# A change to a kernel

A Trainium2 kernel in Tile for eight cores. Each change is traced through the code before it is run; then its result is given, and at the end why.

## The inputs

From the reference program:

~~~python
D_MODEL = 1024
BATCH = 1
SEQ = 1024
DEPTH = 1
HEAD_DIM = 64
N_Q_HEADS = 8
N_KV_HEADS = 2
Q_PER_KV = N_Q_HEADS // N_KV_HEADS
ATTN_WIDTH = N_Q_HEADS * HEAD_DIM
KV_WIDTH = N_KV_HEADS * HEAD_DIM
WINDOW = 128
BLOCK = 128
N_BUCKETS = 32
MAX_DISTANCE = 128
SSM_HEAD_DIM = 64
SSM_HEADS = 8
SSM_GROUPS = 2
HEADS_PER_GROUP = SSM_HEADS // SSM_GROUPS
SSM_WIDTH = SSM_HEADS * SSM_HEAD_DIM
D_STATE = 128
CONV_K = 4
CHUNK = 128
XBC_WIDTH = SSM_WIDTH + 2 * SSM_GROUPS * D_STATE
MIX_WIDTH = ATTN_WIDTH + SSM_WIDTH
IN_WIDTH = ATTN_WIDTH + 2 * KV_WIDTH + SSM_WIDTH + XBC_WIDTH + SSM_HEADS
D_FF = -(-8 * D_MODEL // (3 * 256)) * 256
EPS = 1e-6
kernel_name = "hymba_swa_sink_ssd_adaln_block"
_first_inputs = setup_float32
_narrow_inputs = setup_float32
~~~

The reference program's inputs, by name, type and shape, before any split over the cores:

~~~text
x: bfloat16 [1, 1024, 1024]
c: bfloat16 [1, 1024]
ada_w: bfloat16 [1, 1024, 6144]
ada_b: bfloat16 [1, 6144]
norm1: bfloat16 [1, 1024]
w_in: bfloat16 [1, 1024, 2312]
conv_w: bfloat16 [1, 4, 1024]
conv_b: bfloat16 [1, 1024]
dt_bias: bfloat16 [1, 8]
A_log: bfloat16 [1, 8]
D_skip: bfloat16 [1, 8]
sinks: bfloat16 [1, 8]
attn_out_norm: bfloat16 [1, 512]
ssm_out_norm: bfloat16 [1, 512]
w_o: bfloat16 [1, 1024, 1024]
norm2: bfloat16 [1, 1024]
w_gate_up: bfloat16 [1, 1024, 5632]
w_down: bfloat16 [1, 2816, 1024]
rel_bias: bfloat16 [32, 8]
final_norm: bfloat16 [1024]
~~~

## The kernel

This version passes the check below. Parts that the changes do not touch are left out, as marked.

~~~python
from contextlib import ExitStack
import ml_dtypes
import numpy as np
from concourse import bass, mybir
from concourse.libnrt import (
    TRN2_NUM_CORES_PER_NODE as NODE,
    PhysicalAddress,
    get_dma_mask_from_physical,
    logical_to_physical_core_id,
)
I32 = mybir.dt.int32
BF, F16, F32 = mybir.dt.bfloat16, mybir.dt.float16, mybir.dt.float32
F = mybir.ActivationFunctionType
A = mybir.AluOpType
# ... lines 15 to 35 left out
def _consts():
    bf = ml_dtypes.bfloat16
    mats = np.zeros((128, 512), np.float32)
# ... lines 39 to 50 left out
    flags = np.zeros((8, 128, 16), np.float32)
    for r in range(8):
        p = r // 2
        row = np.zeros(16, np.float32)
        row[0] = NEG if p == 0 else 0.0
        row[1] = 0.0 if p == 0 else 1.0
# ... lines 57 to 60 left out
        flags[r] = row
# ... lines 62 to 80 left out
def kernel(tc, ins, outs):
    nc = tc.nc
    V, S, G, T = nc.vector, nc.scalar, nc.gpsimd, nc.tensor
    mats_np, oh_np, flags_np, blk_np = _consts()
    mats_d = nc.inline_tensor(mats_np, name="mats_const")
    oh_d = nc.inline_tensor(oh_np, name="onehot_const")
# ... lines 87 to 89 left out
    ins = {k: v[:] for k, v in ins.items()}
    EXPLN, TANH, SILU = "natural_log_exp_and_others", "exp_and_others", "silu_and_others"
    ET = mybir.EngineType
    es = ExitStack()
    with es:
# ... lines 95 to 97 left out
        dp = es.enter_context(tc.tile_pool(name="dp", bufs=1, space=bass.MemoryType.DRAM))
        def ps(shape, dt=F32, name="ps"):
            return pp.tile(shape, dt, name=name, tag="b")
        def ct(shape, dt, name, tag=None):
            return cp.tile(shape, dt, name=name, tag=tag or name)
# ... lines 103 to 116 left out
        rx2 = ct([128, 2, 1024], BF, "rx2")
        gath = ct([128, 2, 3, 1024], BF, "gath")
        cc = es.enter_context(
            tc.collective(
                replica_groups=[list(range(8))],
                shared_outs=[ag1[:], ag2[:], agA[:], agD[:], agT[:], rx[:], rx2[:], gath[:]],
# ... lines 123 to 125 left out
        es.enter_context(tc.manual_schedule(engines={ET.PE, ET.Activation, ET.DVE, ET.Pool}))
        sems = list(cc.sems)
        sem = sems.pop
        ada = ct([128, 6144], BF, "ada")
        c_in = ct([128, 1], BF, "c_in")
# ... lines 131 to 140 stand in the diff
                after(d, queue[-depth])
            if gate is not None:
                after(d, gate)
            queue.append(d)
        pid = nc.sync.partition_id()
        par = pid % 2
# ... lines 147 to 156 stand in the diff
        ld(xt[:, 0, :], ins["x"][0, bass.ds((p0 * 256 + 896) % 1024, 128), :], 8)
        ld(mats[:, 0:128], mats_d[:, 0:128], 8)
        prA = ct([64, 128], BF, "prA")
# ... lines 160 to 166 stand in the diff
        G.dma_start(out=prB[8:16, :], in_=cwb)
        ident = mats[:, 0:128]
        triu = mats[:, 128:256]
        anti = mats[:, 256:384]
        slow = mats[:, 384:512]
        kz = ct([128, 2, 384], F16, "kz")
# ... lines 173 to 186 left out
        def rstd_v(dst, ms):
# ... lines 188 to 193 left out
            for o in (y, dst):
                V.tensor_tensor(t, y, y, A.mult)
                V.tensor_tensor(t, t, w, A.mult)
                V.tensor_scalar(t, t, -0.5, 1.5, A.mult, A.add)
                V.tensor_tensor(o, y, t, A.mult)
        ce = ct([128, 1], F32, "ce")
        cond = ct([128, 1], F16, "cond")
        S.activation(ce[:], c_in[:], F.Exp, scale=-1.0)
        V.tensor_scalar(ce[:], ce[:], 1.0, None, A.add)
        V.reciprocal(ce[:], ce[:])
        V.tensor_tensor(cond[:], ce[:], c_in[:], A.mult)
        kzf = kz[:].rearrange("p e f -> p (e f)")
        def warm(n):
# ... lines 207 to 238 stand in the diff
        ld(flags[:], flags_d[bass.ds(pid, 1), :, :].rearrange("o p f -> (o p) f"), 5)
        ld(wz[:, :, 256:260], win[:, :, bass.ds(par * 4 + 2304, 4)], 5)
        ld(wx[:, :, 0:256], win[:, :, bass.ds(par * 256 + 1280, 256)], 4)
        ld(wx[:, :, 256:384], win[:, :, bass.ds(par * 128 + 1792, 128)], 3)
        ld(wx[:, :, 384:512], win[:, :, bass.ds(par * 128 + 2048, 128)], 3)
        ld(ada[:, 2048:4096], ins["ada_w"][0, :, 2048:4096], 3)
        ld(wv[:], win[:, :, bass.ds(par * 64 + 640, 64)], 3)
        ld(ada[:, 4096:6144], ins["ada_w"][0, :, 4096:6144], 3)
        ld(wz[:, :, 0:256], win[:, :, bass.ds(par * 256 + 768, 256)], 3)
        blk = ct([8, 2, 512], BF, "blk")
# ... lines 249 to 282 stand in the diff
        rs = ct([128, 3], F32, "rs")
        def square_v(dst, src, acc):
            V.tensor_tensor_reduce(dst, src, src, 1.0 / 1024, 0.0, A.mult, A.add, acc)
# ... lines 286 to 295 stand in the diff
            V.tensor_scalar(dgx[:, t, :], ident, rs[:, t : t + 1], None, A.mult)
        cbr = ct([1, 512], BF, "cbr")
        G.dma_start(out=cbr[:, 0:256], in_=ins["conv_b"][:, bass.ds(gpar * 256, 256)])
        cbv = ins["conv_b"].rearrange("o (s f) -> o s f", f=256)
        G.dma_start(
            out=cbr[:, 256:512].rearrange("o (s f) -> o s f", s=2), in_=cbv[:, 2:4, bass.ds(gpar * 128, 128)]
        )
        id16 = ct([128, 128], F16, "id16")
# ... lines 304 to 312 stand in the diff
        pxt = []
        for k in range(8):
            p_ = ps([128, 384], name="pxt")
            for t in (1, 2, 0):
                o = t * 128
                T.matmul(p_[:, o : o + 128], xt[:, t, k * 128 : k * 128 + 128], dgx[:, t, :], start=True, stop=True)
            pxt.append(p_)
        V.tensor_reduce(mod[:, 0:16], ag1[:].rearrange("p r j -> p j r"), AX, A.add)
        V.tensor_tensor(mod[:, 0:16], mod[:, 0:16], pc[:, 0:16], A.add)
        V.scalar_tensor_tensor(a1[:], mod[:, 8:16], 1.0, pc[:, 48:56], A.add, A.mult)
        for k in range(8):
            if k % 2 == 0:
# ... lines 325 to 335 stand in the diff
            return ap.rearrange("p (j r) -> p j r", r=4)
        def b64(ap, n=4):
            return ap.unsqueeze(2).to_broadcast([128, n, 64])
        def hv(ap):
            return ap.rearrange("p (r d) -> p r d", d=64)
        qT = ct([128, 2, 256], F16, "qT")
# ... lines 342 to 347 stand in the diff
                for k in range(8):
                    T.matmul(
                        pq[u][:],
                        wq[:, k, u * 128 : u * 128 + 128],
                        hT[:, k, 128 + j * 128 : 256 + j * 128],
# ... lines 353 to 361 stand in the diff
        bias0 = ct([128, 4, 128], BF, "bias0")
        V.tensor_scalar(bias0[:], bias[:, :, 0:128], flags[:, 0:1], None, A.add)
        xbT = ct([128, 4, 264], F16, "xbT")
        def xproj(u, e):
            px = ps([128, 259], name="px")
            for k in range(8):
                T.matmul(px[:], wx[:, k, u * 128 : u * 128 + 128], hT[:, k, 125:384], start=k == 0, stop=k == 7)
            if e is S:
# ... lines 370 to 377 stand in the diff
        V.tensor_copy(hb[:], phb[:])
        dtb, alg, dsk, snk = (hb[:, 4 * n : 4 * n + 4] for n in range(4))
        pdt = ps([128, 8], name="pdt")
        for j in range(2):
            for k in range(8):
                T.matmul(
                    pdt[:, 4 * j : 4 * j + 4],
                    hT[:, k, 128 + j * 128 : 256 + j * 128],
# ... lines 386 to 400 left out
        dt_ = ct([128, 8], F32, "dt_")
# ... lines 402 to 405 left out
        def decay_ops(j):
            for r in range(4):
                G.tensor_scalar(lts_t[:, j, r, :], slow, dtA[:, 4 * j + r : 4 * j + r + 1], None, A.mult)
        xcT = ct([128, 4, 256], BF, "xcT")
        def conv(u):
            pcv = ps([128, 256], name="pcv")
            T.matmul(pcv[:], cb16[:, u * 128 : u * 128 + 128], ones16[:], start=True, stop=False)
            for k in (3, 2, 1, 0):
                T.matmul(pcv[:], diag[:, 4 * k + u, :], xbT[:, u, k : k + 256], start=False, stop=k == 0)
            th = wk.tile([128, 256], F32, name="th", tag="c")
            S.activation(th[:], pcv[:], F.Tanh)
            V.scalar_tensor_tensor(xcT[:, u, :], th[:], 1.0, pcv[:], A.add, A.mult)
        ya = ct([128, 2, 256], F16, "ya")
        ssA = ct([128, 2], F32, "ssA")
        at = [{}, {}]
        def scores(j):
# ... lines 422 to 426 left out
            for u in range(2):
                p_ = ps([128, 2, 256], name="pscore")
# ... lines 429 to 443 left out
        def rowmax(j):
            a = at[j]
            for u in range(2):
                V.tensor_reduce(a["mx"][:, 2 * u : 2 * u + 2], a["s"][u][:], AX, A.max)
            V.tensor_tensor(a["mx"][:], a["mx"][:], snk, A.max)
            V.tensor_tensor(a["esk"][:], snk, a["mx"][:], A.subtract)
            V.tensor_scalar(a["mx"][:], a["mx"][:], -1.0, None, A.mult)
        def probs(j, h0=0, h1=4):
            a = at[j]
            if h0 == 0:
                a["P"] = wk.tile([128, 4, 256], F16, name="Pm", tag="a")
            for h in range(h0, h1):
                S.activation(
                    a["P"][:, h, :],
                    a["s"][h // 2][:, h % 2, :],
                    F.Exp,
                    bias=a["mx"][:, h : h + 1],
                    accum_out=a["rsum"][:, h : h + 1],
                )
            if h1 == 4:
                S.activation(a["esk"][:], a["esk"][:], F.Exp)
        def ptrans(j):
            a = at[j]
            ppt = ps([128, 4, 128], F16, "ppt")
            ppt2 = ps([128, 4, 128], F16, "ppt")
            for h in range(4):
                for s_ in range(2):
# ... lines 471 to 478 stand in the diff
        def pvalue(j):
            a = at[j]
            po = ps([128, 4, 64], name="po")
            for h in range(4):
                for s_ in range(2):
                    T.matmul(po[:, h, :], a["PT"][:, 2 * h + s_, :], vt[:, j + s_, :], start=s_ == 0, stop=s_ == 1)
            V.tensor_tensor(hv(ya[:, j, :]), po[:], b64(a["rsum"][:]), A.mult)
            sj = wk.tile([128, 256], BF, name="sj")
            S.activation(sj[:], ya[:, j, :], F.Square, scale=512 ** -0.5, accum_out=ssA[:, j : j + 1])
            s_ = sem()
            n_ = cc.remote_dma_broadcast_einops(agA[:, j, :], ssA[:, j : j + 1], remote_sem=s_, repeat="R p f -> S p (R f)")
            cc.wait_inc(s_, n_, acquire=[agA[:, j, :]])
        def mod2_send():
            pm2 = ps([128, 32], name="pm2")
            for j in range(32):
                T.matmul(pm2[:, j : j + 1], ada[:, 2048 + j * 128 : 2176 + j * 128], cond[:], start=True, stop=True)
            m2 = ct([128, 32], F32, "m2")
            V.tensor_copy(m2[:], pm2[:])
            s_ = sem()
            n2 = cc.remote_dma_broadcast_einops(ag2[:], m2[:], remote_sem=s_, repeat="R p f -> S p R f")
            cc.wait_inc(s_, n2, acquire=[ag2[:]])
        g16 = ct([128, 32], F16, "g16")
        def mod2_recv():
            red = ct([128, 4, 32], F32, "red")
            G.tensor_tensor(red[:], ag2[:, 0:4, :], ag2[:, 4:8, :], A.add)
            G.tensor_tensor(red[:, 0:2, :], red[:, 0:2, :], red[:, 2:4, :], A.add)
            G.tensor_tensor(red[:, 0, :], red[:, 0, :], red[:, 1, :], A.add)
            G.tensor_tensor(mod[:, 16:48], red[:, 0, :], pc[:, 16:48], A.add)
            G.tensor_copy(g16[:, 0:8], mod[:, 16:24])
            G.tensor_scalar(red[:, 1, 0:8], mod[:, 32:40], 1.0, None, A.add)
            G.tensor_tensor(g16[:, 16:24], red[:, 1, 0:8], pc[:, 56:64], A.mult)
            G.tensor_copy(g16[:, 24:32], mod[:, 24:32])
            G.tensor_copy(g16[:, 8:16], mod[:, 40:48])
        sh8 = ct([8, 128], F16, "sh8")
        def shift_rows():
# ... lines 514 to 520 stand in the diff
                    c_ = n * 8 + hf * 4 + j
                    T.matmul(
                        pg[:, j * 128 : j * 128 + 128],
                        g16[:, c_ : c_ + 1].to_broadcast([128, 128]),
                        id16[:],
# ... lines 526 to 532 stand in the diff
        flat2 = lambda ap: ap.rearrange("p j f -> p (j f)")
        zs = ct([128, 2, 256], F32, "zs")
        Ez = ct([128, 2, 256], F32, "Ez")
        def zproj(j):
# ... lines 537 to 558 stand in the diff
            V.tensor_tensor(W[:, j], at[j]["L"][:], cbm[:].unsqueeze(1).to_broadcast([128, 4, 128]), A.mult)
        def ssd_y(j):
            py = ps([128, 256], name="py")
            for r in range(4):
                o = slice(r * 64, r * 64 + 64)
                T.matmul(py[:, o], W[:, j, r, :], xdt[:, j, o], start=True, stop=False)
                T.matmul(py[:, o], dI[:, r, :], xr[:, j, o], start=False, stop=True)
            V.tensor_tensor(yd[:, j, :], py[:], zs[:, j, :], A.mult)
# ... lines 567 to 570 left out
        def carry_weights():
            G.tensor_tensor(De[:], agDq[:, 0:3, bass.ds(gpar, 1), :].rearrange("p q g f -> p q (g f)"), fl4(2), A.mult)
            G.tensor_tensor(De[:], De[:], fl4(5), A.add)
            G.tensor_copy(wts[:, 0], fl4(2))
            G.tensor_tensor(wts[:, 0, 1, :], wts[:, 0, 1, :], De[:, 2, :], A.mult)
            G.tensor_tensor(De[:, 1, :], De[:, 1, :], De[:, 2, :], A.mult)
            G.tensor_tensor(wts[:, 0, 0, :], wts[:, 0, 0, :], De[:, 1, :], A.mult)
            G.tensor_tensor(wts[:, 1], wts[:, 0], cd[:, 0, :].unsqueeze(1).to_broadcast([128, 3, 4]), A.mult)
        yT = ct([128, 2, 4, 128], BF, "yT")
        agTq = agT[:].rearrange("p (q g) f -> p q g f", g=2)
        def carry(j):
            m_ = mst[:, j].rearrange("p q (r d) -> p q r d", d=64)
            src = agTq[:, 0:3, bass.ds(vpar, 1), :].rearrange("p q g (r d) -> p q (g r) d", d=64)
            V.tensor_tensor(m_, src, wts[:, j].unsqueeze(3).to_broadcast([128, 3, 4, 64]), A.mult)
        def state_out(j):
            cs = slice(j * 128, j * 128 + 128)
            pyo = ps([128, 256], name="pyo")
            at[j]["pyo"] = pyo
            if j:
# ... lines 590 to 611 stand in the diff
            pt2 = ps([128, 2, 128], name="pty")
# ... lines 613 to 621 stand in the diff
                p_ = ps([128, 512], name="pw")
                for f in (2, 3, 0, 1):
                    T.matmul(p_[:], yT[:, j, f, :], wo[:, f, o], start=f == 2, stop=f == 1)
                V.tensor_tensor(tx[:, j, o], p_[:], gb[:, 0, o], A.mult)
        def swap(dst, src, cuts):
            ss_ = [sem() for _ in cuts]
            for r, route, incoming in _arms(tc, [ET.Pool]):
                to = route(r ^ 1)
                for s_, (a, b) in zip(ss_, cuts):
                    cc.remote_dma(dst[:, a:b], src[:, a:b], remote_sem=s_, **to)
# ... lines 632 to 637 stand in the diff
        CUTS = [(0, 512), (512, 768), (768, 1024)]
        def resid(j, d, a, b, cuts=HALVES):
            for n, (lo, hi) in enumerate(cuts):
                p_ = ps([128, 512], name="pw")
                d[j, n] = p_[:, 0 : hi - lo]
                T.matmul(d[j, n], ident, a[:, lo:hi], start=True, stop=False)
                T.matmul(d[j, n], ident, b[:, lo:hi], start=False, stop=False)
        def shift_start(j):
            fin[j]["pt"] = []
            for hf in range(2):
                pt = ps([128, 4, 128], name="pth")
                T.matmul(pt[:].rearrange("p k f -> p (k f)"), sh8[:], blk[:, hf, :], start=True, stop=False)
                fin[j]["pt"].append(pt)
        def ffn_in(j):
            s2 = wk.tile([128, 2], F32, name="s2")
            x1a = wk.tile([128, 1024], BF, name="x1a", tag="a")
            fin[j]["x1a"] = x1a
            hs = [slice(0, 512), slice(512, 1024)]
            for hf in range(2):
# ... lines 657 to 664 stand in the diff
            dg = wk.tile([128, 128], F16, name="dg")
            V.tensor_scalar(dg[:], id16[:], r1[:], None, A.mult)
            fin[j]["dg"] = dg
        def ffn_in2(j):
            dg, x1a = fin[j]["dg"], fin[j]["x1a"]
            rows = slice(j * 128, j * 128 + 128)
            for hf in range(2):
                pt = fin[j]["pt"][hf]
                for k_ in range(4):
                    c_ = slice((hf * 4 + k_) * 128, (hf * 4 + k_) * 128 + 128)
                    T.matmul(pt[:, k_, :], x1a[:, c_], dg[:], start=False, stop=k_ == 3)
                if hf:
                    V.tensor_copy(h2T[:, 4:8, rows], pt[:])
                else:
                    S.activation(h2T[:, 0:4, rows], pt[:], F.Copy)
        def x1_copy(j):
# ... lines 681 to 686 stand in the diff
            pgu = ps([128, 2, 2, 128], name="pgu")
            for i in range(n):
                for w_, wt in ((0, wg), (1, wu)):
                    for k in range(8):
                        T.matmul(
                            pgu[:, w_, i, :],
                            wt[:, k, (i0 + i) * 128 : (i0 + i) * 128 + 128],
                            h2T[:, k, rows],
                            start=k == 0,
# ... lines 696 to 702 stand in the diff
            p_ = ps([128, 512], name="pd")
# ... lines 704 to 718 stand in the diff
            fin[j]["s2"] = s2
            for n, (a, b) in enumerate(cuts):
                dst = pd[j, n]
                T.matmul(dst, ident, rx2[:, j, a:b], start=False, stop=True)
                S.activation(sq[:, a:b], dst, F.Square, scale=1.0 / 32, accum_out=s2[:, n : n + 1])
        def final(j, cuts):
            s2 = fin[j]["s2"]
            r1 = wk.tile([128, 1], F32, name="r1f")
            V.tensor_reduce(r1[:], s2[:], AX, A.add)
# ... lines 728 to 734 left out
        def gather(j):
            ss_ = [sem() for _ in range(3)]
            for r, route, incoming in _arms(tc, [ET.Pool, ET.SP]):
                p_, g_ = r // 2, r % 2
                if p_:
                    dst = gath[:, j, p_ - 1, g_ * 512 : g_ * 512 + 512]
                    cc.remote_dma(dst, yo[:, j, g_, :], remote_sem=ss_[p_ - 1], **route(0))
                if r == 0:
                    nc.sync.dma_start(out=ov[j, :, 0], in_=yo[:, j].rearrange("p h f -> p (h f)"))
                    for q, s_ in enumerate(ss_):
                        n_ = incoming(2 * q + 2) + incoming(2 * q + 3)
# ... lines 746 to 764 stand in the diff
        S.activation(ecd[:], acs[:], F.Exp)
        cd = jr(ecd[:, 8:16])
        Dp = ct([128, 4], F32, "Dp")
        V.tensor_tensor(Dp[:], cd[:, 0, :], cd[:, 1, :], A.mult)
# ... lines 769 to 774 stand in the diff
        V.tensor_tensor(dtd[:, 8:12], dec[:, 4:8], dt_[:, 0:4], A.mult)
        conv(0)
# ... lines 777 to 794 stand in the diff
        Tm = ct([128, 256], BF, "Tm")
        V.tensor_copy(Tm[:], pT[:])
# ... lines 797 to 802 stand in the diff
        for t in range(3):
# ... lines 804 to 884 stand in the diff
        resid(0, pd, x1[:, 0], td[:, 0])
        final_sum(0, HALVES)
        final(0, HALVES)
        gather(0)
        for i0 in (4, 6, 8, 10):
            ffn_up(1, i0)
        S.preload_act_table_set(EXPLN)
# ... lines 892 to 898 left out
~~~

## The check

Each version is built for the chip and then run in the instruction-level simulator with its race detector on. The run must end, and the outputs must be finite and agree with the reference within bounds. A version can fail by a data race, a semaphore race, a deadlock, NaN or inf, wrong values, a read of memory that it has not written, or a refusal by the build. The simulator fills memory that was never written with NaN and refuses most reads of bytes that still belong to an earlier tile. Tile gives a tile its slot at its first write; tiles of one tag take their slots in the order in which the code first writes them, while other ready work may be reordered; a deadlock over slots is found when the kernel is built.

## Change 1, to the kernel above

~~~diff
--- before.py
+++ after.py
@@ -131,10 +131,14 @@
         mats = ct([128, 512], BF, "mats")
         row = lambda ap, n: ap.rearrange("o (r f) -> (o r) f", r=n)
         nc.scalar.dma_start(out=c_in[:], in_=ins["c"].rearrange("o (p f) -> p (o f)", f=1))
-        nc.scalar.dma_start(out=ada[:, 1024:2048], in_=ins["ada_w"][0, :, 1024:2048])
+        nc.scalar.dma_start(out=ada[:, 512:2048], in_=ins["ada_w"][0, :, 512:2048])
+        S.preload_act_table_set(EXPLN)
+        queue = [nc.sync.dma_start(out=ada[:, 0:512], in_=ins["ada_w"][0, :, 0:512])]
+        relb = ct([33, 4], BF, "relb")
+        V.memset(relb[:], 1.0)
         oh = ct([33, 384], BF, "oh")
-        nc.scalar.dma_start(out=oh[:], in_=oh_d[:, :])
-        queue = [nc.sync.dma_start(out=ada[:, 0:1024], in_=ins["ada_w"][0, :, 0:1024])]
+        G.dma_start(out=oh[:], in_=oh_d[:, :])
+        G.dma_start(out=relb[0:32, :], in_=ins["rel_bias"])
         def ld(dst, src, depth=2, gate=None):
             d = nc.sync.dma_start(out=dst, in_=src)
             if len(queue) >= depth:
@@ -147,10 +151,6 @@
         p0 = pid // 2
         gpar = nc.gpsimd.partition_id() % 2
         vpar = nc.vector.partition_id() % 2
-        relb = ct([33, 4], BF, "relb")
-        V.memset(relb[:], 1.0)
-        nc.scalar.dma_start(out=relb[0:32, :], in_=ins["rel_bias"])
-        S.preload_act_table_set(EXPLN)
         xt = ct([128, 3, 1024], BF, "xt")
         ld(xt[:, 1, :], ins["x"][0, bass.ds(p0 * 256, 128), :], 8)
         ld(xt[:, 2, :], ins["x"][0, bass.ds(p0 * 256 + 128, 128), :], 8)
@@ -160,7 +160,7 @@
         nc.sync.dma_start(out=prA[0:48, :], in_=row(ins["ada_b"], 48))
         nc.sync.dma_start(out=prA[48:56, :], in_=row(ins["norm1"], 8))
         nc.sync.dma_start(out=prA[56:64, :], in_=row(ins["norm2"], 8))
-        prB = ct([20, 128], BF, "prB")
+        prB = ct([16, 128], BF, "prB")
         cwx = ins["conv_w"][0, :, bass.ds(gpar * 256, 256)].rearrange("k (u f) -> k u f", u=2)
         G.dma_start(out=prB[0:8, :], in_=cwx)
         cwb = ins["conv_w"][0].rearrange("k (s f) -> k s f", f=256)[:, 2:4, bass.ds(gpar * 128, 128)]
@@ -207,32 +207,35 @@
             p_ = ps([128, 512], name="warm")
             for _ in range(n):
                 T.matmul(p_[:], kzf[:, 0:128], kzf[:, 0:512], start=True, stop=True)
-        warm(2)
-        pf = ps([4, 384], name="pf")
-        T.matmul(pf[:], relb[:], oh[:], start=True, stop=True)
-        fb = ct([4, 384], BF, "fb")
-        V.tensor_copy(fb[:], pf[:])
-        fdr = dp.tile([4, 384], BF, name="fdr")
-        G.dma_start(out=fdr[:], in_=fb[:])
-        G.dma_start(out=prB[16:18, :], in_=row(ins["attn_out_norm"], 2))
-        G.dma_start(out=prB[18:20, :], in_=row(ins["ssm_out_norm"], 2))
-        warm(2)
+        warm(3)
         pm = ps([128, 16], name="pm")
         for j in range(16):
             T.matmul(pm[:, j : j + 1], ada[:, j * 128 : j * 128 + 128], cond[:], start=True, stop=True)
-        warm(5)
+        pf = ps([4, 384], name="pf")
+        T.matmul(pf[:], relb[:], oh[:], start=True, stop=True)
+        warm(3)
         m1 = ct([128, 16], F32, "m1")
         m1_ready = V.tensor_copy(m1[:], pm[:])
         s_ = sem()
         n1 = cc.remote_dma_broadcast_einops(ag1[:], m1[:], remote_sem=s_, repeat="R p f -> S p R f")
         cc.wait_inc(s_, n1, acquire=[ag1[:]])
+        fb = ct([4, 384], BF, "fb")
+        V.tensor_copy(fb[:], pf[:])
+        fdr = dp.tile([4, 384], BF, name="fdr")
+        G.dma_start(out=fdr[:], in_=fb[:])
+        hrow = ct([1, 16], BF, "hrow")
+        for n, nm in enumerate(("dt_bias", "A_log", "D_skip", "sinks")):
+            G.dma_start(out=hrow[:, 4 * n : 4 * n + 4], in_=ins[nm])
+        bias = ct([128, 4, 256], BF, "bias")
+        fd = fdr[:]
+        win_ap = bass.AP(tensor=fd.tensor, offset=fd.offset, ap=[[1, 128], [384, 4], [1, 256]])
+        G.dma_start(out=bias[:], in_=win_ap)
         win = ins["w_in"][0].rearrange("(k p) c -> p k c", p=128)
         wx = ct([128, 8, 512], BF, "wx")
         wq = ct([128, 8, 384], BF, "wq")
         wv = ct([128, 8, 64], BF, "wv")
         wz = ct([128, 8, 260], BF, "wz")
         ld(wq[:, :, 256:320], win[:, :, bass.ds(par * 64 + 512, 64)], 8, gate=m1_ready)
-        ld(wq[:, :, 320:384], win[:, :, bass.ds(par * 64 + 512, 64)], 4)
         ld(wq[:, :, 0:256], win[:, :, bass.ds(par * 256, 256)], 4)
         ld(mats[:, 128:512], mats_d[:, 128:512], 4)
         flags = ct([128, 16], F32, "flags")
@@ -249,34 +252,26 @@
         ld(blk[:].rearrange("p h f -> p (h f)"), blk_d[:, :], 3)
         wo = ct([128, 4, 1024], BF, "wo")
         wov = ins["w_o"][0]
-        ld(wo[:, 2:4, :], wov[bass.ds(par * 256 + 512, 256), :].rearrange("(t p) d -> p t d", p=128))
-        ld(wo[:, 0:2, :], wov[bass.ds(par * 256, 256), :].rearrange("(t p) d -> p t d", p=128))
+        for f, o in ((2, 512), (3, 640), (0, 0), (1, 128)):
+            ld(wo[:, f, :], wov[bass.ds(par * 256 + o, 128), :], 3)
         wgu_in = ins["w_gate_up"][0].rearrange("(k p) c -> p k c", p=128)
         wg = ct([128, 8, 1408], BF, "wg")
         wu = ct([128, 8, 1408], BF, "wu")
-        chunks = [(o, 256) for o in range(0, 1280, 256)] + [(1280, 128)]
-        for o, n in chunks:
-            ld(wg[:, :, o : o + n], wgu_in[:, :, bass.ds(par * 1408 + o, n)])
-            ld(wu[:, :, o : o + n], wgu_in[:, :, bass.ds(par * 1408 + 2816 + o, n)])
+        for o in range(0, 1408, 128):
+            ld(wg[:, :, o : o + 128], wgu_in[:, :, bass.ds(par * 1408 + o, 128)], 3)
+            ld(wu[:, :, o : o + 128], wgu_in[:, :, bass.ds(par * 1408 + 2816 + o, 128)], 3)
         wd = ct([128, 11, 1024], BF, "wd")
         wdv = ins["w_down"][0].rearrange("(t p) d -> p t d", p=128)
-        for o, n in ((0, 2), (2, 2), (4, 2), (6, 2), (8, 2), (10, 1)):
-            ld(wd[:, o : o + n, :], wdv[:, o : o + n, :])
+        for f in range(11):
+            ld(wd[:, f, :], wdv[:, f, :], 3)
         fnb = ct([128, 1024], BF, "fnb")
         fn_ap = ins["final_norm"]
         ld(fnb[:], bass.AP(tensor=fn_ap.tensor, offset=fn_ap.offset, ap=[[0, 128], [1, 1024]]))
-        hrow = ct([1, 16], BF, "hrow")
-        for n, nm in enumerate(("dt_bias", "A_log", "D_skip", "sinks")):
-            G.dma_start(out=hrow[:, 4 * n : 4 * n + 4], in_=ins[nm])
-        bias = ct([128, 4, 256], BF, "bias")
-        fd = fdr[:]
-        win_ap = bass.AP(tensor=fd.tensor, offset=fd.offset, ap=[[1, 128], [384, 4], [1, 256]])
-        G.dma_start(out=bias[:], in_=win_ap)
         ptp = ps([128, 64], BF, "ptp")
         T.transpose(ptp[:], prA[:], mats[0:64, 0:64])
-        ptb = ps([128, 20], BF, "ptb")
-        T.transpose(ptb[:], prB[:], mats[0:20, 0:20])
-        warm(3)
+        ptb = ps([128, 16], BF, "ptb")
+        T.transpose(ptb[:], prB[:], mats[0:16, 0:16])
+        warm(2)
         sq = ct([128, 1024], BF, "sq")
         sqv = ct([128, 1024], BF, "sqv", "diag")
         ss = ct([128, 4], F32, "ss")
@@ -286,10 +281,12 @@
         S.activation(sq[:], xt[:, 1, :], F.Square, scale=1.0 / 32, accum_out=ss[:, 1:2])
         square_v(sqv[:], xt[:, 2, :], ss[:, 2:3])
         S.activation(sq[:, 0:512], xt[:, 0, 0:512], F.Square, scale=1.0 / 32, accum_out=ss[:, 0:1])
+        square_v(sqv[:, 0:512], xt[:, 0, 512:1024], ss[:, 3:4])
+        V.tensor_tensor(ss[:, 0:1], ss[:, 0:1], ss[:, 3:4], A.add)
         pc = ct([128, 64], F32, "pc")
         V.tensor_copy(pc[:], ptp[:])
-        square_v(sqv[:, 0:512], xt[:, 0, 512:1024], ss[:, 3:4])
-        V.tensor_tensor(ss[:, 0:1], ss[:, 0:1], ss[:, 3:4], A.add)
+        pcb = ct([128, 16], F32, "pcb")
+        V.tensor_copy(pcb[:], ptb[:])
         rstd(rs[:], ss[:, 0:3])
         dgx = ct([128, 3, 128], F16, "dgx")
         for t in (1, 2, 0):
@@ -304,9 +301,17 @@
         triuf = ct([128, 128], F32, "triuf")
         G.tensor_copy(id16[:], ident)
         G.tensor_copy(triuf[:], triu)
-        pcb = ct([128, 20], F32, "pcb")
-        V.tensor_copy(pcb[:], ptb[:])
-        G.tensor_scalar(pcb[:, 18:20], pcb[:, 18:20], 0.5, None, A.mult)
+        diag = ct([128, 16, 128], BF, "diag")
+        def taps(u, e=V):
+            for k in range(4):
+                c_ = 2 * k + u if u < 2 else 6 + 2 * k + u
+                e.tensor_scalar(diag[:, 4 * k + u, :], ident, pcb[:, c_ : c_ + 1], 0.5, A.mult, A.mult)
+        G.tensor_copy(wq[:, :, 320:384], wq[:, :, 256:320])
+        taps(0, G)
+        taps(1, G)
+        prC = ct([4, 128], BF, "prC")
+        G.dma_start(out=prC[0:2, :], in_=row(ins["attn_out_norm"], 2))
+        G.dma_start(out=prC[2:4, :], in_=row(ins["ssm_out_norm"], 2))
         mod = ct([128, 48], F32, "mod")
         a1 = ct([128, 8], F32, "a1")
         hT = ct([128, 8, 384], F16, "hT")
@@ -325,11 +330,6 @@
                 V.tensor_scalar(hT[:, k, :], pxt[k][:], a1[:, k : k + 1], mod[:, k : k + 1], A.mult, A.add)
             else:
                 S.activation(hT[:, k, :], pxt[k][:], F.Identity, bias=mod[:, k : k + 1], scale=a1[:, k : k + 1])
-        diag = ct([128, 16, 128], BF, "diag")
-        def taps(u, e=V):
-            for k in range(4):
-                c_ = 2 * k + u if u < 2 else 6 + 2 * k + u
-                e.tensor_scalar(diag[:, 4 * k + u, :], ident, pcb[:, c_ : c_ + 1], 0.5, A.mult, A.mult)
         def b2(ap):
             return ap.unsqueeze(1).to_broadcast([128, 2, 4])
         def jr(ap):
@@ -342,6 +342,7 @@
         pk = ps([128, 384], name="pk")
         for k in range(8):
             T.matmul(pk[:], wq[:, k, 256:384], hT[:, k, :], start=k == 0, stop=k == 7)
+        G.tensor_scalar(hT[:, :, 125:128], hT[:, :, 125:128], flags[:, 1:2], None, A.mult)
         def qproj(j):
             pq = [ps([128, 128], name="pq") for _ in range(2)]
             for u in range(2):
@@ -353,9 +354,10 @@
                         start=k == 0,
                         stop=k == 7,
                     )
+            for u in range(2):
                 S.activation(qT[:, u, j * 128 : j * 128 + 128], pq[u][:], F.Copy, scale=0.125)
-        taps(0, G)
-        taps(1, G)
+        taps(2, G)
+        taps(3, G)
         V.tensor_copy(kz[0:64, 0, :], pk[0:64, :])
         V.tensor_copy(kz[64:128, 1, :], pk[64:128, :])
         qproj(0)
@@ -370,8 +372,12 @@
                 S.activation(xbT[:, u, 0:259], px[:], F.Copy)
             else:
                 V.tensor_copy(xbT[:, u, 0:259], px[:])
-            G.tensor_scalar(xbT[:, u, 0:3], xbT[:, u, 0:3], flags[:, 1:2], None, A.mult)
         xproj(0, S)
+        pn = ps([128, 4], BF, "pn")
+        T.transpose(pn[:], prC[:], mats[0:4, 0:4])
+        pcn = ct([128, 4], F32, "pcn")
+        V.tensor_copy(pcn[:], pn[:])
+        V.tensor_scalar(pcn[:, 2:4], pcn[:, 2:4], 0.5, None, A.mult)
         phb = ps([128, 16], name="phb")
         T.matmul(phb[:], ones1[:], hrow[:], start=True, stop=True)
         hb = ct([128, 16], F32, "hb")
@@ -471,8 +477,11 @@
                     T.transpose(
                         (ppt, ppt2)[h // 2][:, 2 * (h % 2) + s_, :], a["P"][:, h, s_ * 128 : s_ * 128 + 128], id16[:]
                     )
+            a["ppt"] = ppt, ppt2
+        def ptcopy(j):
+            a = at[j]
             a["PT"] = wk.tile([128, 8, 128], F16, name="PT", tag="b")
-            for o, p_ in ((0, ppt), (4, ppt2)):
+            for o, p_ in ((0, a["ppt"][0]), (4, a["ppt"][1])):
                 V.tensor_copy(a["PT"][:, o : o + 4, :], p_[:])
             V.tensor_tensor(a["rsum"][:], a["rsum"][:], a["esk"][:], A.add)
             V.reciprocal(a["rsum"][:], a["rsum"][:])
@@ -514,7 +523,7 @@
             pg = ps([8, 128], F16, name="psh")
             T.transpose(pg[:], g16[:, 24:32], id16[:])
             V.tensor_copy(sh8[:], pg[:])
-        def spread(n, dst):
+        def spread(n, dst, scale=1.0):
             for hf in range(2):
                 pg = ps([128, 512], name="pg")
                 for j in range(4):
@@ -526,7 +535,7 @@
                         start=True,
                         stop=True,
                     )
-                S.activation(dst[:, hf * 512 : hf * 512 + 512], pg[:], F.Copy)
+                S.activation(dst[:, hf * 512 : hf * 512 + 512], pg[:], F.Copy, scale=scale)
         mid2 = ct([128, 7, 256], BF, "mid2")
         xdt, xdec, Br = mid2[:, 0:2], mid2[:, 2:5], mid2[:, 5].rearrange("p (j f) -> p j f", j=2)
         xr = ct([128, 2, 256], BF, "xr")
@@ -537,22 +546,29 @@
             pz = ps([128, 256], name="pz")
             for k in range(8):
                 T.matmul(pz[:], hT[:, k, 128 + j * 128 : 256 + j * 128], wz[:, k, 0:256], start=k == 0, stop=k == 7)
+            return pz
+        def zsilu(j, src):
             th = wk.tile([128, 256], F32, name="th", tag="c")
-            S.activation(th[:], pz[:], F.Tanh, scale=0.5)
-            V.scalar_tensor_tensor(zs[:, j, :], th[:], 1.0, pz[:], A.add, A.mult)
+            S.activation(th[:], src, F.Tanh, scale=0.5)
+            V.scalar_tensor_tensor(zs[:, j, :], th[:], 1.0, src, A.add, A.mult)
         def gate_decay(j):
-            G.tensor_tensor(hv(Ez[:, j, :]), hv(zs[:, j, :]), b64(ecd[:, 4 * j : 4 * j + 4]), A.mult)
+            V.tensor_tensor(hv(Ez[:, j, :]), hv(zs[:, j, :]), b64(ecd[:, 4 * j : 4 * j + 4]), A.mult)
+        mid = ct([128, 3, 1024], BF, "mid", "wx")
+        W = mid[:, 0].rearrange("p (j r f) -> p j r f", j=2, r=4)
+        mst = mid[:, 1:3].rearrange("p j f -> p (j f)")[:, 0:1536].rearrange("p (j q f) -> p j q f", j=2, q=3)
         yd = ct([128, 2, 256], F32, "yd")
         def ssd_mats(j):
-            cs = slice(j * 128, j * 128 + 128)
             pb = ps([128, 4, 128], name="pb")
             for r in range(4):
                 T.matmul(pb[:, r, :], lts_t[:, j, r, :], triuf[:], start=True, stop=True)
             L = wk.tile([128, 4, 128], BF, name="L", tag="b")
             S.activation(L[:], pb[:], F.Exp)
+            at[j]["L"] = L
+        def ssd_cb(j):
+            cs = slice(j * 128, j * 128 + 128)
             pcb_ = ps([128, 128], name="pcb")
             T.matmul(pcb_[:], xcT[:, 2, cs], xcT[:, 3, cs], start=True, stop=True)
-            at[j]["L"], at[j]["cb"] = L, pcb_
+            at[j]["cb"] = pcb_
         def ssd_w(j):
             cbm = wk.tile([128, 128], BF, name="cbm")
             V.tensor_tensor(cbm[:], at[j]["cb"][:], triu, A.mult)
@@ -590,22 +606,28 @@
                 T.matmul(pyo[:], xcT[:, 3, cs], S0[:], start=True, stop=False)
             for q in range(3):
                 T.matmul(pyo[:], xcT[:, 3, cs], mst[:, j, q, :], start=(q == 0 and j == 0), stop=q == 2)
-        def mixer_out(j):
+        def mix_gate(j):
             pyo = at[j]["pyo"]
             yg = wk.tile([128, 256], F32, name="yg", tag="c")
+            at[j]["yg"] = yg
             V.tensor_tensor(yg[:], pyo[:], Ez[:, j, :], A.mult)
             V.tensor_tensor(yg[:], yg[:], yd[:, j, :], A.add)
+        def mix_norm(j):
+            yg = at[j]["yg"]
             sj = wk.tile([128, 256], BF, name="sj")
             rr = wk.tile([128, 2], F32, name="rr")
-            S.activation(sj[:], yg[:], F.Square, scale=1.0 / 32, accum_out=rr[:, 0:1])
             r8 = wk.tile([128, 8], F32, name="r8")
             V.tensor_tensor(r8[:], agA[:, j, :], flags[:, 8:16], A.mult)
             V.tensor_reduce(rr[:, 1:2], r8[:], AX, A.add)
+            S.activation(sj[:], yg[:], F.Square, scale=1.0 / 32, accum_out=rr[:, 0:1])
             (rstd_v if j else rstd)(rr[:], rr[:])
             yn = wk.tile([128, 256], F16, name="yns")
             V.tensor_scalar(yn[:], yg[:], rr[:, 0:1], None, A.mult)
             dg = wk.tile([128, 128], F16, name="dg")
             V.tensor_scalar(dg[:], id16[:], rr[:, 1:2], None, A.mult)
+            at[j]["yn"], at[j]["dg"] = yn, dg
+        def mix_t(j):
+            yn, dg = at[j]["yn"], at[j]["dg"]
             pt = ps([128, 2, 128], F16, "pty")
             for u in range(2):
                 T.transpose(pt[:, u, :], yn[:, u * 128 : u * 128 + 128], id16[:])
@@ -613,9 +635,9 @@
             for u in range(2):
                 T.matmul(pt2[:, u, :], ya[:, j, u * 128 : u * 128 + 128], dg[:], start=True, stop=True)
             for u in range(2):
-                V.tensor_scalar(yT[:, j, 2 + u, :], pt[:, u, :], pcb[:, 18 + u : 19 + u], None, A.mult)
+                V.tensor_scalar(yT[:, j, 2 + u, :], pt[:, u, :], pcn[:, 2 + u : 3 + u], None, A.mult)
             for u in range(2):
-                S.activation(yT[:, j, u, :], pt2[:, u, :], F.Copy, scale=pcb[:, 16 + u : 17 + u])
+                S.activation(yT[:, j, u, :], pt2[:, u, :], F.Copy, scale=pcn[:, u : u + 1])
         def w_out(j):
             for hf in range(2):
                 o = slice(hf * 512, hf * 512 + 512)
@@ -632,6 +654,7 @@
             for s_, (a, b) in zip(ss_, cuts):
                 cc.wait_inc(s_, 16, acquire=[dst[:, a:b]], expected_ns=2000)
         x1 = xt[:, 0:2].bitcast(F16)
+        h2T = ct([128, 8, 256], F16, "h2T", "wq")
         pw = {}
         fin = [{}, {}]
         HALVES = [(0, 512), (512, 1024)]
@@ -657,8 +680,7 @@
                 T.matmul(pw[j, hf], ident, rx[:, j, hs[hf]], start=False, stop=True)
             for hf in range(2):
                 S.activation(sq[:, hs[hf]], pw[j, hf], F.Square, scale=1.0 / 32, accum_out=s2[:, hf : hf + 1])
-            for hf in (1, 0):
-                V.tensor_tensor(x1a[:, hs[hf]], pw[j, hf], a2b[:, hs[hf]], A.mult)
+                V.tensor_tensor(x1a[:, hs[1 - hf]], pw[j, 1 - hf], a2b[:, hs[1 - hf]], A.mult)
             r1 = wk.tile([128, 1], F32, name="r1f")
             V.tensor_tensor(r1[:], s2[:, 0:1], s2[:, 1:2], A.add)
             (rstd_v if j else rstd)(r1[:], r1[:])
@@ -681,6 +703,7 @@
             for hf in range(2):
                 o = slice(hf * 512, hf * 512 + 512)
                 S.activation(x1[:, j, o], pw[j, hf], F.Copy)
+        actT = ct([128, 11, 256], BF, "actT", "hT")
         def ffn_up(j, i0):
             rows = slice(j * 128, j * 128 + 128)
             n = min(2, 11 - i0)
@@ -696,7 +719,8 @@
                             stop=k == 7,
                         )
             sg = wk.tile([128, 2, 128], F32, name="sg", tag="c")
-            S.activation(sg[:, 0:n, :], pgu[:, 0, 0:n, :], F.Silu)
+            S.activation(sg[:, 0:n, :], pgu[:, 0, 0:n, :], F.Tanh, scale=0.5)
+            V.scalar_tensor_tensor(sg[:, 0:n, :], sg[:, 0:n, :], 1.0, pgu[:, 0, 0:n, :], A.add, A.mult)
             V.tensor_tensor(actT[:, i0 : i0 + n, rows], sg[:, 0:n, :], pgu[:, 1, 0:n, :], A.mult)
         pd = {}
         def ffn_down(j, a, b):
@@ -704,15 +728,15 @@
             for f in range(11):
                 T.matmul(p_[:, 0 : b - a], actT[:, f, j * 128 : j * 128 + 128], wd[:, f, a:b], start=f == 0, stop=f == 10)
             V.tensor_tensor(td[:, j, a:b], p_[:, 0 : b - a], gb[:, 1, a:b], A.mult)
-        def ffn_down0():
-            p_ = [ps([128, 512], name="pd") for _ in range(2)]
-            for f in range(11):
+        def ffn_down0(f0, f1):
+            for f in range(f0, f1):
                 for hf in range(2):
                     o = slice(hf * 512, hf * 512 + 512)
-                    T.matmul(p_[hf][:], actT[:, f, 0:128], wd[:, f, o], start=f == 0, stop=f == 10)
-            for hf in range(2):
-                o = slice(hf * 512, hf * 512 + 512)
-                V.tensor_tensor(td[:, 0, o], p_[hf][:], gb[:, 1, o], A.mult)
+                    T.matmul(down0[hf][:], actT[:, f, 0:128], wd[:, f, o], start=f == 0, stop=f == 10)
+            if f1 == 11:
+                for hf in range(2):
+                    o = slice(hf * 512, hf * 512 + 512)
+                    V.tensor_tensor(td[:, 0, o], down0[hf][:], gb[:, 1, o], A.mult)
         def final_sum(j, cuts):
             s2 = wk.tile([128, 4], F32, name="s2")
             V.memset(s2[:], 0.0)
@@ -746,19 +770,20 @@
                         cc.wait_inc(s_, n_, acquire=[gath[:, j, q]])
                         nc.sync.dma_start(out=ov[j, :, q + 1], in_=gath[:, j, q])
         scores(0)
+        dI = ct([128, 4, 128], BF, "dI")
+        for r in range(4):
+            G.tensor_scalar(dI[:, r, :], ident, dsk[:, r : r + 1], None, A.mult)
         rowmax(0)
         pa = ps([128, 16], name="pa")
         T.matmul(pa[:, 0:8], triuf[:], dtA[:], start=True, stop=True)
         T.matmul(pa[:, 8:16], onesf[:], dtA[:], start=True, stop=True)
         xproj(1, S)
         probs(0, 0, 2)
-        decay_ops(0)
         acs = ct([128, 16], F32, "acs")
         V.tensor_copy(acs[:], pa[:])
         dec = ct([128, 12], F32, "dec")
         V.tensor_tensor(dec[:, 4:12], acs[:, 8:16], acs[:, 0:8], A.subtract)
         V.tensor_tensor(dec[:, 0:4], dec[:, 4:8], acs[:, 12:16], A.add)
-        taps(2)
         xproj(2, V)
         S.activation(dec[:], dec[:], F.Exp)
         ecd = ct([128, 16], F32, "ecd")
@@ -769,6 +794,7 @@
         s_ = sem()
         nD = cc.remote_dma_broadcast_einops(agD[:], Dp[:], remote_sem=s_, repeat="R p f -> S p R f")
         cc.wait_inc(s_, nD, acquire=[agD[:]])
+        decay_ops(0)
         dtd = ct([128, 12], F32, "dtd")
         V.tensor_tensor(dtd[:, 0:4], dec[:, 0:4], dt_[:, 0:4], A.mult)
         V.tensor_tensor(dtd[:, 4:8], dec[:, 8:12], dt_[:, 4:8], A.mult)
@@ -777,18 +803,19 @@
         probs(0, 2, 3)
         conv(1)
         probs(0, 3, 4)
+        carry_weights()
         conv(2)
-        carry_weights()
         ptx = ps([128, 2, 256], BF, "ptx")
         for u in range(2):
             for j in range(2):
                 T.transpose(ptx[:, j, u * 128 : u * 128 + 128], xcT[:, u, j * 128 : j * 128 + 128], ident)
         V.tensor_tensor(hv(flat2(xdec[:, 0:2, :])), hv(ptx[:].rearrange("p j f -> p (j f)")), b64(dtd[:, 0:8], 8), A.mult)
-        ptrans(0)
+        mod2_send()
         ptB = ps([128, 2, 128], BF, "ptB")
         for j in range(2):
             T.transpose(ptB[:, j, :], xcT[:, 2, j * 128 : j * 128 + 128], ident)
         S.activation(Br, ptB[:], F.Copy)
+        ptrans(0)
         pT = ps([128, 256], name="pT")
         for j in range(2):
             T.matmul(pT[:], Br[:, j, :], xdec[:, j, :], start=j == 0, stop=j == 1)
@@ -797,6 +824,7 @@
         s_ = sem()
         nT = cc.remote_dma_broadcast_einops(agT[:], Tm[:], remote_sem=s_, repeat="R p f -> S p R f")
         cc.wait_inc(s_, nT, acquire=[agT[:]])
+        ptcopy(0)
         S.activation(xr[:], ptx[:], F.Copy)
         vt = ct([128, 3, 64], F16, "vt")
         pv = ps([128, 3, 64], name="pv")
@@ -804,81 +832,88 @@
             for k in range(8):
                 T.matmul(pv[:, t, :], hT[:, k, t * 128 : t * 128 + 128], wv[:, k, :], start=k == 0, stop=k == 7)
         S.activation(vt[:], pv[:], F.Copy)
+        xproj(3, S)
         pvalue(0)
-        xproj(3, S)
-        taps(3)
-        conv(3)
-        mod2_send()
         late = ct([128, 6, 1024], BF, "late", "ada")
         td, yo = late[:, 0:2], late[:, 2:4].rearrange("p j (h f) -> p j h f", h=2)
-        gb = ct([128, 2, 1024], F16, "gb", "diag")
         a2b = late[:, 4].bitcast(F16)
-        decay_ops(1)
-        dI = ct([128, 4, 128], BF, "dI")
-        for r in range(4):
-            V.tensor_scalar(dI[:, r, :], ident, dsk[:, r : r + 1], None, A.mult)
-        V.tensor_tensor(hv(flat2(xdt)), hv(flat2(xr[:])), b64(dt_[:], 8), A.mult)
+        mod2_recv()
+        G.tensor_tensor(hv(flat2(xdt)), hv(flat2(xr[:])), b64(dt_[:], 8), A.mult)
         mid = ct([128, 3, 1024], BF, "mid", "wx")
         W = mid[:, 0].rearrange("p (j r f) -> p j r f", j=2, r=4)
         mst = mid[:, 1:3].rearrange("p j f -> p (j f)")[:, 0:1536].rearrange("p (j q f) -> p j q f", j=2, q=3)
         ssd_mats(0)
-        zproj(0)
+        conv(3)
+        ssd_cb(0)
+        gb = ct([128, 2, 1024], F16, "gb", "diag")
         ssd_w(0)
+        pz0 = zproj(0)
+        zsilu(0, pz0[:])
+        S.preload_act_table_set(EXPLN)
+        decay_ops(1)
         carry(0)
         gate_decay(0)
+        ssd_y(0)
         state_out(0)
-        ssd_y(0)
-        zproj(1)
-        S.preload_act_table_set(EXPLN)
+        mix_gate(0)
+        pz1 = zproj(1)
+        S.activation(zs[:, 1, :], pz1[:], F.Copy)
+        spread(0, gb[:, 0])
+        mix_norm(0)
         qproj(1)
         tx = ct([128, 2, 1024], BF, "tx", "wz")
         h2T = ct([128, 8, 256], F16, "h2T", "wq")
         actT = ct([128, 11, 256], BF, "actT", "hT")
-        mod2_recv()
-        scores(1)
-        spread(0, gb[:, 0])
-        mixer_out(0)
+        mix_t(0)
         w_out(0)
         swap(rx[:, 0], tx[:, 0], HALVES)
-        rowmax(1)
-        gate_decay(1)
-        probs(1)
+        scores(1)
         spread(2, a2b)
         shift_rows()
+        rowmax(1)
         ssd_mats(1)
-        ssd_w(1)
+        ssd_cb(1)
         resid(0, pw, xt[:, 1, :], tx[:, 0])
         shift_start(0)
+        ffn_in(0)
+        S.preload_act_table_set(TANH)
+        ffn_in2(0)
+        probs(1)
+        ssd_w(1)
         V.tensor_tensor(hv(xdec[:, 2, :]), hv(xr[:, 0, :]), b64(dtd[:, 8:12]), A.mult)
+        carry(1)
+        zsilu(1, zs[:, 1, :])
+        gate_decay(1)
+        ffn_up(0, 0)
+        x1_copy(0)
         pS = ps([128, 256], name="pS")
         T.matmul(pS[:], Br[:, 0, :], xdec[:, 2, :], start=True, stop=True)
-        ffn_in(0)
-        ffn_in2(0)
-        S.preload_act_table_set(SILU)
         S0 = ct([128, 256], BF, "S0")
         V.tensor_copy(S0[:], pS[:])
-        carry(1)
-        ffn_up(0, 0)
-        x1_copy(0)
+        ffn_up(0, 2)
         ptrans(1)
-        ffn_up(0, 2)
-        pvalue(1)
+        ptcopy(1)
         ssd_y(1)
         state_out(1)
         ffn_up(0, 4)
-        mixer_out(1)
-        spread(1, gb[:, 1])
+        pvalue(1)
+        mix_gate(1)
+        spread(1, gb[:, 1], 0.5)
         ffn_up(0, 6)
+        mix_norm(1)
+        ffn_up(0, 8)
+        mix_t(1)
         w_out(1)
         swap(rx[:, 1], tx[:, 1], HALVES)
-        ffn_up(0, 8)
         ffn_up(0, 10)
+        down0 = [ps([128, 512], name="pd") for _ in range(2)]
+        ffn_down0(0, 6)
         resid(1, pw, xt[:, 2, :], tx[:, 1])
         shift_start(1)
         ffn_in(1)
-        ffn_down0()
+        ffn_down0(6, 11)
+        swap(rx2[:, 0], td[:, 0], HALVES)
         ffn_in2(1)
-        swap(rx2[:, 0], td[:, 0], HALVES)
         ffn_up(1, 0)
         x1_copy(1)
         ffn_up(1, 2)
~~~

### Trace

1. The hunks, in order.
   - Loads: `ada` split at 512; `oh` and `relb` move to the Pool queue; `prB` shrinks to 16 rows.
   - Start: `fb`, `fdr`, `hrow` and `bias` follow the `m1` send; `wq[:, :, 320:384]` loses its DMA.
   - Weights: `wo`, `wg`, `wu`, `wd` in smaller pieces.
   - Norms: `pcb` is 16 wide and earlier; `prC`/`pn`/`pcn` are new; `taps` go to Pool.
   - Edge mask moves from `xbT` to `hT[:, :, 125:128]`.
   - `ptcopy`, `zsilu`, `ssd_cb`, `mix_gate`, `mix_norm`, `mix_t` are split out; `spread` takes a scale.
   - `mid` (tag `wx`), `h2T` (`wq`), `actT` (`hT`) are declared early while the later declarations stay.
   - `ffn_up` uses Tanh; `ffn_down0` is cut in two over `down0`; the tail is reordered.

2. Loads. `ada` columns 0:512 and 512:2048 cover the 16 blocks that `pm` reads. For `wo`, the old `(t p)` view put rows 512 and 640 in f=2,3 and 0 and 128 in f=0,1, all plus `par * 256`; the new pairs match. `range(0, 1408, 128)` gives 11 chunks, last 1280:1408. `wd` has 11 rows. Every byte is still written.

3. Who writes `wq[:, :, 320:384]` now? `G.tensor_copy(wq[:, :, 320:384], wq[:, :, 256:320])`. The removed DMA read the same source columns `par * 64 + 512`, so the contents agree, and the copy stands before the `pk` matmuls in the code. It is SBUF to SBUF on Pool, which is legal.

4. `fdr` and `bias`: the write `G.dma_start(out=fdr[:], in_=fb[:])` precedes the read through `win_ap`, a hand-built pattern on the same tensor. The Trainium skill's DMA page says queue order does not order a DMA that reads another's bytes; a completion wait is needed. `win_ap` names `fd.tensor`, the tile's own tensor, so the dependency is visible in the operand. Only the distance between the two shrinks.

5. Norm columns. `taps` uses `c_ = 2k+u` (0..7) and `6+2k+u` (8..15), inside 16. `pcb` is copied on VectorE before `taps(0, G)`. `diag` shares its tag with `sqv`; the last `square_v` now precedes `taps`, so the slot frees without needing Pool. `prC` rows 0:2 and 2:4 are both loaded, transposed into `pn` (four columns, an even count) and copied to `pcn`; 2:4 is halved. `mix_t` reads `pcn[:, 2 + u]` and `pcn[:, u]`, the old columns 18+u and 16+u.

6. Mask. `px` reads `hT[:, k, 125:384]`, so its columns 0..2 are `hT` 125..127. Zeroing those before `xproj` gives zeros in `xbT[:, u, 0:3]`. Who else reads them? `pk` precedes the mask. `vt` with t=0 follows it. `flags[:, 1]` is 0 only for p=0, where `flags[:, 0]` is NEG and `bias0` adds it to the first block's scores, so those V rows weigh nothing. Elsewhere the factor is 1.0.

7. Does the double declaration give a function the wrong tile? `W`, `mst`, `h2T` and `actT` are locals of `kernel` read by nested functions when called. `ssd_w(0)`, `carry(0)`, `ffn_in2(0)` and `ffn_up(0, 0)` all run after the second assignments, so all writers and readers use the second tiles. The first tiles are never written, and a slot goes at the first write, so they occupy nothing. `xproj(1..3)` still read `wx` in place: `W` is first written by `ssd_w(0)`, after `xproj(3)`. `h2T` comes after `qproj(1)`; `actT` after `zproj(1)`, `qproj(1)` and `vt`.

8. Other reused tags. `gb` over `diag`: first written by `spread(0, ...)`, after `conv(3)`. `tx` over `wz`: after `zproj(1)`. `late` over `ada`: after `mod2_send`. These orders all fall the right way.

9. `wk` tag "c": `yg` of j=1 lives from `mix_gate(1)` to `mix_norm(1)`, with `ffn_up(0, 6)` writing `sg` in between. One slot would stall ScalarE for ever. How many slots? Before the change, `probs(1)` wrote `Pm` (tag "a"), `ffn_in(0)` wrote `x1a` (tag "a") and `ffn_in2(0)` read it ahead of `ptrans(1)`; that needs two, and that version passes. The pool therefore has at least two, and `yg` plus one `sg` fits. `dg` is shared by `mix_norm` and `ffn_in`, with no overlap: `mix_t(1)` ends before `ffn_in(1)`.

10. PSUM slots (PSUM has eight banks; the pool line is left out). The peak is at `shift_start(0)`: `pscore` 2, which may be held until `probs(1)`, `pcb` 1, `pw` 2, `pth` 2, total 7. `ffn_in2(0)` frees two, `probs(1)` two, `ssd_w(1)` one. Later `down0` 2, `pw` 2, `pth` 2 make 6. At `ptrans(0)`, `ptx`, `ppt`, `ppt2`, `pT` are four, each freed by a copy that needs no later matmul. No cycle. `down0` stays open between its halves, but in its own banks, so no other start clears its bits.

11. Cross-core waits. Pool: the D send, `decay_ops(0)`, `carry_weights` (waits for agD), the `m2`, T and A sends, then `mod2_recv` (waits for ag2). Every send precedes the first wait that depends on peers' equivalents. `Dp` needs VectorE work that does not wait on Pool's later items. `ssd_y(0)` needs `xdt` from Pool, behind `mod2_recv`, whose senders are all ahead. `ffn_in(0)` needs the peer's `tx[:, 0]`, sent earlier in every stream. The number of `sem()` calls is unchanged.

12. Arithmetic. `sg` becomes (tanh(g/2)+1)·g = 2·silu(g); `spread(1, gb[:, 1], 0.5)` halves `gb[:, 1]`, which both `ffn_down` and `ffn_down0` use. `zsilu(1, zs[:, 1, :])` updates in place with identical patterns after the Tanh has read. Its first input is the ScalarE copy of `pz1`, so it is written.

13. Tables. EXPLN is loaded before the `rstd` calls of `mix_norm(0)` and `ffn_in(0)`; TANH follows, and the Trainium skill's ScalarE page puts exp and tanh in that set. In `mix_norm` and `ffn_in`, j=1 uses `rstd_v`. No Silu remains in the printed lines.

14. Operands. The new Pool work (`dI`, `xdt`, `taps`, mask) touches SBUF only; `gate_decay` on VectorE reads SBUF; the `ffn_up` multiply has one PSUM input. Space grows only by `prC` and `pcn`.

15. Nothing traced leads to a fault. The riskiest access is the `W`/`h2T`/`actT` writes under doubly declared tiles, closed by the later `mid = ct(...)`, `h2T = ct(...)`, `actT = ct(...)` binding before any use; next is `yg` across `ffn_up(0, 6)`, closed by the two slots. The forecast is a pass, with remaining doubt over left-out lines.

Verdict before the run: it passes the check (chance of passing: 76 in 100).

### Result

The version passed the check.

## Why change 1 passed

A near version read memory that it had not written, or went out of bounds:

~~~text
concourse.bass_interp.WorkerFailure: Worker process crashed during simulation: 1 (exit code 1), 2 (exit code 1), 3 (exit code 1), 4 (exit code 1), 5 (exit code 1), 6 (exit code 1), 7 (exit code 1), 8 (exit code 1)
Worker 1 raised RuntimeError: Attempt to read data for sbuf tensor xcT_457 (id: 72) accessed memory that's uninitialized
(The other workers' errors are in this exception's `raised`, and on stderr.)
~~~

From that version to this one:

~~~diff
--- before.py
+++ after.py
@@ -559,5 +559,4 @@
         yd = ct([128, 2, 256], F32, "yd")
         def ssd_mats(j):
-            cs = slice(j * 128, j * 128 + 128)
             pb = ps([128, 4, 128], name="pb")
             for r in range(4):
@@ -565,7 +564,10 @@
             L = wk.tile([128, 4, 128], BF, name="L", tag="b")
             S.activation(L[:], pb[:], F.Exp)
+            at[j]["L"] = L
+        def ssd_cb(j):
+            cs = slice(j * 128, j * 128 + 128)
             pcb_ = ps([128, 128], name="pcb")
             T.matmul(pcb_[:], xcT[:, 2, cs], xcT[:, 3, cs], start=True, stop=True)
-            at[j]["L"], at[j]["cb"] = L, pcb_
+            at[j]["cb"] = pcb_
         def ssd_w(j):
             cbm = wk.tile([128, 128], BF, name="cbm")
@@ -843,4 +845,5 @@
         ssd_mats(0)
         conv(3)
+        ssd_cb(0)
         gb = ct([128, 2, 1024], F16, "gb", "diag")
         ssd_w(0)
@@ -870,4 +873,5 @@
         rowmax(1)
         ssd_mats(1)
+        ssd_cb(1)
         resid(0, pw, xt[:, 1, :], tx[:, 0])
         shift_start(0)
~~~

The change moves `conv(3)` from before `mod2_send()` to after `ssd_mats(0)`. `xcT[:, 3, :]` is written only by `V.scalar_tensor_tensor(xcT[:, u, :], ...)` in `conv(3)`, and the C-B product reads it: `T.matmul(pcb_[:], xcT[:, 2, cs], xcT[:, 3, cs], ...)`. In the earlier kernel that matmul sat in `ssd_mats`, and `conv(3)` ran well before `ssd_mats(0)`. Here the matmul is in `ssd_cb`, called as `ssd_cb(0)` after `conv(3)`, and before `ssd_w(0)` reads `at[j]["cb"]`. What stays in `ssd_mats` reads only `lts_t` and `triuf`, so its exponential may run ahead of the convolution.

The near version kept the matmul inside `ssd_mats`, so `ssd_mats(0)` read row 3 before `conv(3)` stood in the code. Its message names `xcT_457` as uninitialized; it does not name the reading instruction, but this matmul is the only reader of `xcT` that the repair moves, and the moved version passed. Row 2 was already written by `conv(2)`.

The rule comes from the code and the message: a dependency goes from a write to a read that the code places after it, so a read placed earlier waits for nothing. The simulator refused those bytes; the near version's behaviour on a chip is not run.

The trace in hindsight. The forecast was right. The deciding place was missed: step 1 lists `ssd_cb` as split out, but no later step asks who writes `xcT[:, 3, cs]` before it, although `conv(3)` moved behind `ssd_mats(0)`. Step 15 names the doubly declared tiles as the riskiest access instead; step 7's point that the later bindings come before every use holds.

Step 10 is wrong about the peak: the `pxt` loop writes eight tiles of one bank each before the code reads any of them, against its seven at `shift_start(0)`; the change leaves that loop as it was, so the forecast does not suffer. Step 6 relies on `scores` adding `bias0`, in lines left out, and step 10 on the eight banks with the pool line left out. The pass settles, for this check (build and simulator), the doubts over `yg` across `ffn_up(0, 6)`, the PSUM slots and the `hT` mask.

To carry over. When a change moves a producer call such as `conv(3)` later, list every helper that reads its rows and check that each call now stands after it, including matmuls inside a helper named for something else.
